# A change to a kernel

A Trainium2 kernel in raw Bass. Each change is traced through the code before it is run; then its result is given, and at the end why.

## The inputs

From the reference program:

~~~python
D_MODEL = 1024
BATCH = 1
SEQ = 512
DEPTH = 2
DEC_BATCH = 8
DEC_SEQ = 1
PAST_LEN = 2048
PAGE_SIZE = 128
N_A_LAYERS = DEPTH // 2
N_B_LAYERS = DEPTH - N_A_LAYERS
GROUP_CH = 16
N_GROUPS = D_MODEL // GROUP_CH
STATE_P = 64
DT_MIN = 0.001
DT_MAX = 0.1
N_HEADS = 16
HEAD_NOPE = 64
HEAD_ROPE = 32
HEAD_V = 64
KV_RANK = 256
Q_RANK = 384
ROPE_BASE = 10000.0
Q_BLOCK = 128
D_FF = 2816
FFN_RES = 0.5
EPS = 1e-6
NEG_BIG = -1e30
kernel_name = "yoco_s5_mla_macaron_step"
~~~

The reference program's inputs, by name, type and shape:

~~~text
x_prompt: float32 [1, 512, 1024]
x_sample: float32 [8, 1, 1024]
state_s5_re: float32 [1, 8, 64, 64]
state_s5_im: float32 [1, 8, 64, 64]
cache_ckv: float32 [160, 128, 256]
cache_kpe: float32 [160, 128, 32]
page_table: int32 [8, 16]
ffn_norm: float32 [2, 2, 1024]
ffn_w_gate: float32 [2, 2, 1024, 2816]
ffn_w_up: float32 [2, 2, 1024, 2816]
ffn_w_down: float32 [2, 2, 2816, 1024]
mix_norm: float32 [2, 1024]
s5_a_re: float32 [1, 64, 64]
s5_a_im: float32 [1, 64, 64]
s5_log_dt: float32 [1, 64]
s5_b_re: float32 [1, 64, 64, 16]
s5_b_im: float32 [1, 64, 64, 16]
s5_c_re: float32 [1, 64, 16, 64]
s5_c_im: float32 [1, 64, 16, 64]
s5_d: float32 [1, 1024]
s5_w_glu_v: float32 [1, 1024, 1024]
s5_w_glu_g: float32 [1, 1024, 1024]
mla_w_dq: float32 [1, 1024, 384]
mla_q_norm: float32 [1, 384]
mla_w_uq: float32 [1, 384, 16, 96]
mla_qn_norm: float32 [1, 64]
mla_qr_norm: float32 [1, 32]
mla_w_o: float32 [1, 1024, 1024]
kv_in_norm: float32 [1024]
kv_w_dkv: float32 [1024, 288]
kv_c_norm: float32 [256]
kv_kpe_norm: float32 [32]
kv_w_uk: float32 [256, 16, 64]
kv_w_uv: float32 [256, 16, 64]
~~~

## The kernel

This version passes the check below. Parts that the changes do not touch are left out, as marked.

~~~python
import math
from contextlib import ExitStack
import numpy as np
import concourse.bass as bass
from concourse import mybir
F32 = mybir.dt.float32
F32R = mybir.dt.float32r
I32 = mybir.dt.int32
BF16 = mybir.dt.bfloat16
ALU = mybir.AluOpType
ACT = mybir.ActivationFunctionType
AX = mybir.AxisListType
P = 128
D = 1024
KD = D // P
SEQ = 512
NB = 8
# ... lines 18 to 26 left out
NS = 64
L = 8
# ... lines 29 to 31 left out
QP = 4
NPAIR = NG // 2
NH = 16
DN = 64
DR = 32
DQ = DN + DR
DV = 64
R = 256
RT = R // P
QR = 384
QT = QR // P
PAST = 2048
PAGE = 128
NPG = PAST // PAGE
# ... lines 46 to 49 left out
HP = 32
NQ = P // HP
KB = PAST // NQ
NJ = R // DR + 1
PAIRS = tuple((2 * k, 2 * k + 1) for k in range(R // DR // 2)) + ((NJ - 1,),)
NT = len(PAIRS)
# ... lines 56 to 61 stand in the diff
G_KV, G_Q, G_C, G_D, G_QN, G_QR, G_KPE, G_ROWS = 48, 56, 59, 61, 69, 70, 71, 72
C_ID, C_MASK, C_ROT, C_BD = 0, 128, 256, 384
C_COS, C_SIN = 512, 512 + TOK
C_ST = C_SIN + TOK
C_PAR = C_ST + 64
C_IND = C_PAR + 2
C_INR = C_IND + HP + 2 * (NH // 2 - 1)
C_S32 = C_INR + HP + 4 * (NH // 4 - 1)
C_E4 = C_S32 + HP
C_SUB = C_E4 + NQ
# ... lines 72 to 76 left out
GROUPS = ((0, 1, 2, 3), (4, 5, 6, 7), (8, 9, 10))
# ... lines 78 to 155 left out
        self.kind, self.load, self.done, self.loads = [], [], [], []
# ... lines 157 to 178 left out
        self.before = [max((m for m in range(n) if self.buf[m] == self.buf[n]), default=None) for n in range(self.n)]
# ... lines 180 to 194 left out
class Chain:
    def __init__(self, eng, sem):
        self.eng, self.sem, self.n = eng, sem, 0
    def __call__(self, ins):
        self.n = self.n + 1
        ins.then_inc(self.sem, 1)
        self.eng.wait_ge(self.sem, self.n)
def yoco_step(nc, inp, out):
# ... lines 203 to 208 left out
    with ctx:
        def take(scope, *tensors):
            return [scope.enter_context(nc.sbuf_tensor(*t)) for t in tensors]
        def sem(name):
            return ctx.enter_context(nc.semaphore(name))
        with ExitStack() as s:
            ctcw, = take(s, ("ctcw", [P, 2, KD * TOK], F32))
            ctc = ctcw[:, :, KD * (TOK - SEQ):].rearrange("p r (n j c) -> p r n j c", n=NPAIR, j=L)
        xh, xl = take(ctx, ("xh", [P, KD, TOK], F32R), ("xl", [P, KD, TOK], F32R))
        x, sq, ta, tb, cst, gain, cT, kpT, ones, epsc, epsw = take(
# ... lines 219 to 221 left out
            ("epsw", [P, HP], F32))
        with ExitStack() as s:
            part, = take(s, ("part", [P, 2, KB], F32))
        sd, rstd, rstc, rbc = take(
# ... lines 226 to 231 stand in the diff
        wh = take(ctx, *[(f"wh{j}", [P, HF * P], F32R) for j in range(2)])
        wl = take(ctx, *[(f"wl{j}", [P, HF * P], F32R) for j in range(2)])
        be0, lst, pt, slot_row = take(ctx, ("be0", [P, KD, P], F32), ("lst", [P, 3, 4, NPAIR], F32), ("pt", [P, NB], I32), ("slot_row", [P, NB], I32))
        with ExitStack() as s:
            hh, hl = take(s, ("hh", [P, NF, TOK], F32R), ("hl", [P, NF, TOK], F32R))
        with ExitStack() as s:
            xof, = take(s, ("xof", [P, 7, 4, HALF], F32))
        with ExitStack() as s:
            yo, yso = take(s, ("yo", [P, 4, D], F32), ("yso", [NB, D], F32))
        with ExitStack() as s:
            xol, xoh, rw = take(s, ("xol", [P, 7, 4, HALF], F32R), ("xoh", [P, 7, 4, HALF], F32R), ("rw", [P, 2, 4 * D], F32))
        with ExitStack() as s:
# ... lines 244 to 265 left out
        with ExitStack() as s:
            qlat, qrep, snew = take(s, ("qlat", [P, RT, NB, NH], F32), ("qrep", [P, NJ, NB * NH + NH], F32),
                                    ("snew", [NB, NB, HP], F32))
            with ExitStack() as m:
                qq, chh, chl, _ = take(m, ("qq", [P, NQT, TOK], F32), ("chh", [P, RT, TOK], F32R),
                                       ("chl", [P, RT, TOK], F32R), ("after_ch", [P, AFTER_CH], F32))
                with ExitStack() as a:
                    cqf, _, cqh, cql, qsq, uk, ukT = take(
                        a, ("cqf", [P, QT, TOK], F32), ("after_cq", [P, 4 * SEQ - QT * TOK], F32), ("cqh", [P, QT, TOK], F32R), ("cql", [P, QT, TOK], F32R),
                        ("qsq", [P, 2, TOK], F32), ("uk", [P, RT, NH * DN], F32), ("ukT", [P, NH // 2, RT, P], F32))
                with ExitStack() as a:
                    qs, kk, vv, pp, pT, maskb, identb, mx, nm, sm, rs = take(
                        a, ("qs", [DQ, 4, SEQ], F32), ("kk", [DQ, 4, SEQ], F32), ("vv", [P, 2, 4, 2 * P], F32), ("pp", [P, 2, 10 * P], F32),
# ... lines 279 to 295 stand in the diff
            return (bufs[first], bufs[1 - first], third_at)[i]
        def slot_h(name, n):
            return slot_buf(name, wh, SEV[name].buf[n], third[0])
        def slot_l(name, n):
            return slot_buf(name, wl, SEV[name].buf[n], third[1])
        sum_1, sum_2, sum_3 = (be0[:, :, :].rearrange("p k m -> p (k m)"), cT[:, :, :].rearrange("p r t -> p (r t)")[:, 0:D],
# ... lines 302 to 304 left out
        lat_rows = tb[:, :, NB * HP:NB * HP + R]
        nwt, wsel = (tb[:, i, 0:NB * HP].rearrange("p (b h) -> p b h", b=NB) for i in range(2))
# ... lines 307 to 340 left out
        def pair_ps(s):
            return ps[:, turned_bank(s):turned_bank(s) + 2, :].rearrange("p a (j t k) -> p t (a j) k", t=2, k=NCH)
        def pair_of(dst, s):
# ... lines 344 to 350 stand in the diff
        parts = (sq[:, :, 0:KB], part[:, :, :])
        of = sq[:, 0, 0:NH // 2 * NB].rearrange("p (i b) -> p i b", b=NB)
        olat = sq[:, 1, 0:RT * NB * NH].rearrange("p (r b h) -> p r b h", r=RT, b=NB)
        ident = cst[:, C_ID:C_ID + P]
        cosT, sinT = cst[:, C_COS:C_COS + TOK], cst[:, C_SIN:C_SIN + TOK]
        w_in = [sem("w_in0"), sem("w_in1")]
        w_hi, w_lo, w_used = sem("w_hi"), sem("w_lo"), sem("w_used")
        x_in = [sem(f"x_in{j}") for j in range(5)]
        c_in, g_in, p_in, g_zero, filled = sem("c_in"), sem("g_in"), sem("p_in"), sem("g_zero"), sem("filled")
        id_in, gf_in, x_free = sem("ident_in"), sem("ffn_gain_in"), sem("x_free")
        g_tr, g_rdy, x_tr, x_upd, sq_rdy, ss_done = (sem(n) for n in ("g_tr", "g_rdy", "x_tr", "x_upd", "sq_rdy", "ss_done"))
        std_rdy, rstd_rdy, rb_rdy = sem("std_rdy"), sem("rstd_rdy"), sem("rb_rdy")
        xn_rdy, xh_rdy, xl_rdy = sem("xn_rdy"), sem("xh_rdy"), sem("xl_rdy")
        f_sig, f_g, f_u, f_t, f_h, f_hi, f_lo, g_sig = (sem(n) for n in ("f_sig", "f_g", "f_u", "f_t", "f_h", "f_hi", "f_lo", "g_sig"))
        m_zero, d_o2, t_in = sem("mla_zero"), sem("dec_o_head"), sem("trig_in")
        dch, ach, gch = sem("dch"), sem("ach"), sem("gch")
        pa, pd = sem("par_act"), sem("par_dve")
        s_in, s_s0, s_tr, s_u, s_z, s_w, s_e, s_ls, s_bb, s_bp, s_ctc, s_sb = (sem("s5_" + n) for n in (
            "in", "state_in", "tr", "u", "param_sb", "prepared", "param_ps", "lam_cols", "bb", "bp", "c_powers", "copied"))
        s_wb, s_x, s_xe, s_sc, s_sn, s_tp, s_ct, s_yp, s_ysp, s_y1 = (sem("s5_" + n) for n in (
            "wb", "x", "x_sb", "scan", "sample", "taps_used", "ct", "y_ps", "ys_ps", "y"))
        s_kd, s_y3, s_q5, s_q6, s_q7, s_fp, s_fe, s_fo = (sem("s5_" + n) for n in (
            "taps_d", "y_copied", "ys_out", "ys_hi", "ys_lo", "fin_ps", "fin", "fin_out"))
        k_ev, k_n, k_rot, k_rdy, k_ch, k_cl, k_op, k_oe, k_out = (sem("kv_" + n) for n in (
            "copied", "norm", "rot", "rdy", "hi", "lo", "out_ps", "out_sb", "out"))
        q_c, q_p, q_ev, q_ss, q_sd, q_rs, q_rb, q_ro, q_rot, q_rdy = (sem("q_" + n) for n in (
            "down", "tile", "copied", "ss", "std", "roots", "rb", "roped", "rot", "rdy"))
        l_in, l_tr, l_ev, l_q, l_qe, l_pe, l_s, l_rdy = (sem("lat_" + n) for n in (
            "in", "tr", "ev", "q", "q_sb", "qpe", "snew", "rdy"))
# ... lines 380 to 390 stand in the diff
        RW_0, RWSH_0, RTAP_0, RTSH_0, RNEW_0, US_0 = 16, 16, 48, [48, 64], 240, 2
        y_tr, y_sb, y_out = sem("y_tr"), sem("y_sb"), sem("y_out")
        y_sa, YA_0 = s_y3, 0
# ... lines 394 to 416 left out
        DQ0, UQ0, PR0, WO0 = at["dq"], at["uq"], at["quad"], at["wo"]
        def halves(ap):
            return ap.rearrange("p (h t) -> p h t", h=2)
        def banks(b, rows=P):
# ... lines 421 to 480 left out
        def query_cols(par):
            def part(first, width, at_):
                def of_(buf, as_read=False):
                    rows = buf[par][:, 0:QT * 4 * DQ].rearrange("p (k m) -> p k m", k=QT)
# ... lines 485 to 488 left out
            def rotary(b):
                def of_(buf, as_read=False):
                    rows = buf[par][:, 0:QT * 4 * DQ].rearrange("p (k m) -> p k m", k=QT)
# ... lines 492 to 496 left out
        def prob(i, h, t):
            w = P * (t + 1)
            if i % 2:
                at_ = (1152, 896, 512, 0)[t]
                return pp[:, h, at_:at_ + w]
            buf, at_ = ((sq, 256), (sq, 0), (tb, 0), (ta, 0))[t]
# ... lines 503 to 558 left out
        def _(sp):
# ... lines 560 to 563 left out
            def load(n, par, src, nk, width=P):
                if not (isinstance(n, int) and n < 2):
                    sp.wait_ge(w_lo, n - 1)
                sp.dma_start(raw[par][:, 0:nk * width].rearrange("p (k m) -> p k m", m=width), src).then_inc(w_in[par], 16)
# ... lines 568 to 634 left out
            sp.wait_ge(w_used, at["glu"] - 1)
            for t in (0, 2, 3):
                rows_in(t)
            sp.wait_ge(w_used, at["glu"])
# ... lines 639 to 667 left out
            sp.wait_ge(w_used, b + 1)
# ... lines 669 to 674 left out
            for j in range(4):
                sp.dma_start(raw[(KV + 2) % 2][:, 0:KD * P].rearrange("p (k r m) -> p k r m", k=KD, r=4)[:, :, j, :],
                             dkv[:, :, R:R + DR]).then_inc(w_in[(KV + 2) % 2], 16)
# ... lines 678 to 685 left out
            sp.dma_start(uk[:, :, :], inp["kv_w_uk"].rearrange("(t p) h d -> p t (h d)", p=P)).then_inc(l_in, 16)
# ... lines 687 to 689 left out
            uvd = inp["kv_w_uv"].rearrange("(t p) h d -> p t (h d)", p=P)
# ... lines 691 to 696 left out
            wo = inp["mla_w_o"][0].rearrange("(k p) f -> p k f", p=P)
# ... lines 698 to 702 left out
            def rope_rows(i):
                sp.wait_ge(q_rdy, i // 2 + 1)
                for h in range(2):
                    r0 = DN * h + DR * (i % 2)
                    sp.dma_start(qs[DN:DQ, 2 * (i % 2) + h, :], qq[r0:r0 + DR, NH // 2 + i // 2, 0:SEQ]).then_inc(a_qs[i % 2], 16)
            def latent_rows(i):
                if i == 0:
                    sp.wait_ge(l_qe, 1)
                for q in range(NQ):
                    sp.dma_start(qrep[DR * i:DR * i + DR, q:NJ - 1:NQ, 0:NB * NH],
                                 qlat[DR * q:DR * q + DR, :, :, :].rearrange("p r b h -> p r (b h)")).then_inc(d_q, 16)
# ... lines 714 to 717 left out
                sp.dma_start(kk[DN:DQ, j, :], kpT[DN:DQ, 0:SEQ]).then_inc(a_kp, 16)
            nope_rows(1)
            rope_rows(0)
            rope_rows(1)
# ... lines 722 to 735 stand in the diff
                load(WO0 + d, (WO0 + d) % 2, wo[:, :, d * P:d * P + P], KD)
            sp.wait_ge(d_ol, 1)
            load_seven("ffn11", 0)
            for d in range(KD - 2, KD):
                load(WO0 + d, (WO0 + d) % 2, wo[:, :, d * P:d * P + P], KD)
            loads_seven("ffn11", 1)
            for d0, d1 in ((0, 4), (4, 6), (6, 7), (7, 8)):
# ... lines 743 to 755 left out
        def _(act):
            own = Chain(act, ach)
            run = nc.scalar.activation
            act.dma_start(cst[:, 0:P], inp["consts"][:, 0:P]).then_inc(id_in, 16)
# ... lines 760 to 762 left out
            def hi(n, par_, width=None):
# ... lines 764 to 767 left out
                if n >= 2:
                    act.wait_ge(w_used, n - 1)
                run(wh[par_][:, 0:size], raw[par_][:, 0:size], ACT.Copy).then_inc(w_hi, 1)
            def his(n, width=None):
                hi(n, n % 2, width)
            def his_q(n):
                act.wait_ge(w_in[n % 2], slots.arrived(n))
                act.wait_ge(w_used, n - 1)
# ... lines 776 to 778 left out
            def hi_loop(n0, i, step, size):
                par_ = n0 % 2
                act.wait_ge(w_in[par_], i * (8 * step) + slots.arrived(n0))
                act.wait_ge(w_used, i * step + (n0 - 1))
# ... lines 783 to 814 left out
            def seven_hi(name, n):
# ... lines 816 to 827 left out
                else:
                    act.wait_ge(w_used, AFTER[name] - 1 + sv.buf[n])
                run(as_slot(name, slot_h(name, n), n), raw_of(name, n), ACT.Copy).then_inc(z_hi, 1)
            def seven(name):
# ... lines 832 to 839 left out
                def hidden_hi(p, c):
                    at_ = 2 * (p - GROUPS[c][0])
                    run(hid(name, c)[0][:, at_:at_ + 2, :], gbuf(p)[:, :, :], ACT.Copy).then_inc(z_hh, 1)
# ... lines 843 to 935 left out
            def kv_std():
                act.wait_ge(ss_done, SQ["kp"] + 1)
                run(sd[:, 0:QTR], ps[:, 4, 0:QTR], ACT.Sqrt, bias=epsc[:, 0:1], scale=1.0 / R)
                run(sd[:, QTR:2 * QTR], ps[:, 5, 0:QTR], ACT.Sqrt, bias=epsc[:, 0:1], scale=1.0 / DR).then_inc(std_rdy, 1)
            def kv_out():
# ... lines 941 to 943 left out
                run(cks[:, :], ps[0:NB, 5, 0:R + DR], ACT.Copy).then_inc(k_oe, 1)
# ... lines 945 to 1010 left out
            act.wait_ge(w_used, at["glu"])
# ... lines 1012 to 1024 left out
            for h in range(2):
                rows = slice(NS * h, NS * h + NS)
# ... lines 1027 to 1033 left out
            def gelu(s):
# ... lines 1035 to 1039 left out
                rows = turned_y[s % 2].rearrange("p (j q h c) -> p h q j c", j=L, q=QP, h=2)
                for h in range(2):
                    run(rows[:, h], ps[:, y_bank(s) + h, :].rearrange("p (q j c) -> p q j c", q=QP, j=L), ACT.Gelu_apprx_tanh).then_inc(xn_rdy, 1)
# ... lines 1043 to 1078 left out
            for d in range(KD):
# ... lines 1080 to 1083 left out
                act.wait_ge(w_used, g0 + 2 * d + 2)
# ... lines 1085 to 1099 left out
            act.wait_ge(w_used, KV + 3)
# ... lines 1101 to 1121 left out
            for i in range(NQT):
                g, m, tile = q_part(i)
                if i % 3 == 2:
                    act.wait_ge(w_used, UQ0 + g + 1)
# ... lines 1126 to 1146 left out
            def keys(i):
                act.wait_ge(a_k, i + 1)
                for h in range(2):
                    last = run(kk[0:DN, 2 * (i % 2) + h, :], ps[DN * h:DN * h + DN, i if i < 2 else 7, :], ACT.Copy)
                last.then_inc(a_ke, 1)
# ... lines 1152 to 1181 left out
            def weighted(i):
                act.wait_ge(a_o, i + 1)
                run(xh[:, i, 0:SEQ], ps[:, 6, :], ACT.Copy).then_inc(a_oh, 1)
            for n in range(NSS):
# ... lines 1186 to 1192 stand in the diff
                if i >= 1:
                    weighted(i - 1)
                probs(i, 0)
                if more:
                    softmax(i + 1, 1)
                if i + 2 < NH // 2:
                    keys(i + 2)
                probs(i, 2)
                if more:
# ... lines 1202 to 1205 left out
            def cache_out(b):
                act.wait_ge(d_o, b + 1)
                run(ob[:, b, :], ps[:, 5 + b % 2, 0:R], ACT.Copy).then_inc(d_oe, 1)
            for b in range(NB):
                act.wait_ge(d_s, (b + 1) * NT)
                for a in range(2):
                    run(parts[a], ps[:, 2 * a:2 * a + 2, :], ACT.Copy).then_inc(d_c, 1)
                if b >= 1:
                    cache_out(b - 1)
                act.wait_ge(d_m, b + 1)
# ... lines 1216 to 1221 stand in the diff
            for j in range(2):
                act.wait_ge(w_in[(WO0 + j) % 2], slots.arrived(WO0 + 2 + j))
                run(w4h[:, j, :], raw[(WO0 + j) % 2][:, 0:KD * P], ACT.Copy).then_inc(w_hi, 1)
                if j == 0:
                    cache_out(NB - 1)
            act.wait_ge(d_l, 1)
            run(lat_rows, ps[:, 5, :].rearrange("p (g l) -> p g l", g=NB // NQ), ACT.Copy).then_inc(d_le, 1)
            act.wait_ge(d_of, 1)
            run(xh[:, :, SEQ:TOK], of[:, :, :], ACT.Copy).then_inc(d_oh, 1)
            for d in range(KD):
                if d < 2:
                    n = WO0 + 4 + d
                    act.wait_ge(w_in[n % 2], slots.arrived(n))
                    act.wait_ge(w_used, WO0 + d + 1)
# ... lines 1236 to 1240 left out
                elif d == KD - 1:
                    high_freed("ffn11", "wo")
                    act.wait_ge(x_upd, UPD["wo"] + KD)
# ... lines 1244 to 1247 left out
        def _(dve):
            own = Chain(dve, dch)
            V = nc.vector
# ... lines 1251 to 1257 left out
            def los(n, width=None):
                lo(n, n % 2, width)
# ... lines 1260 to 1272 left out
            def rms(n, dst=rstd, cols=QTR):
                dve.wait_ge(std_rdy, n)
                V.reciprocal(dst[:, 0:cols], sd[:, 0:cols]).then_inc(rstd_rdy, 1)
# ... lines 1276 to 1281 left out
            def low(name, k, at_):
                g = GAIN[name]
                dve.wait_ge(xh_rdy, at_ + 1)
# ... lines 1285 to 1319 left out
            V.reciprocal(prm(7), prm(21)).then_inc(pd, 1)
# ... lines 1321 to 1328 left out
            def seven(name):
# ... lines 1330 to 1347 left out
                def hidden_lo(p, c, half):
                    h_, l_ = hid(name, c)
                    at_ = 2 * (p - GROUPS[c][0]) + half
                    dve.wait_ge(z_hh, Z["hh"] + p + 1)
                    tt(l_[:, at_, :], gbuf(p)[:, half, :], h_[:, at_, :], ALU.subtract).then_inc(z_hl, 1)
# ... lines 1353 to 1520 left out
            def ffn_first():
                rms_row("ffn00", lambda: los(2))
                for half in range(2):
                    for f in range(HF * half, HF * half + HF):
                        n, j = 2 * f + KD * half, f % 2
                        dve.wait_ge(w_used, n + 1)
# ... lines 1527 to 1529 left out
                        dve.wait_ge(w_used, n + 2)
# ... lines 1531 to 1540 left out
                    for d in range(KD):
# ... lines 1542 to 1546 left out
                        dve.wait_ge(w_used, n + 1)
# ... lines 1548 to 1618 left out
            dve.wait_ge(w_used, at["glu"])
# ... lines 1620 to 1695 left out
            for k in range(RT):
                dve.wait_ge(w_used, KV + k + 1)
# ... lines 1698 to 1701 left out
            dve.wait_ge(w_used, KV + 3)
# ... lines 1703 to 1706 left out
            def latent(k):
                dve.wait_ge(w_used, DQ0 + k + 1)
# ... lines 1709 to 1745 left out
            V.reciprocal(rstc[:, 0:P], sd[:, 0:P]).then_inc(q_rs, 1)
# ... lines 1747 to 1750 left out
            def values(q, part):
                if part and q != 1:
                    dve.wait_ge(w_used, PR0 + q + 1)
# ... lines 1754 to 1806 left out
            maximum(0, 0)
            for n in range(1, NSS):
                maximum(0, n)
                normalise(0, n - 1)
# ... lines 1811 to 1827 stand in the diff
                    maximum(i + 1, 0)
                else:
# ... lines 1830 to 1837 stand in the diff
                if more:
                    maximum(i + 1, 1)
                    normalise(i + 1, 0)
                    maximum(i + 1, 2)
                probs(i, 3)
                if more:
# ... lines 1844 to 1851 left out
                if more:
# ... lines 1853 to 1855 left out
            for k in range(2, NT):
                turned(0, k)
            def wide_lo(j):
                dve.wait_ge(w_hi, WO0 + 3 + j)
                tt(w4l[:, j, :], raw[(WO0 + j) % 2][:, 0:KD * P], w4h[:, j, :], ALU.subtract).then_inc(w_lo, 1)
            for b in range(NB):
# ... lines 1862 to 1867 stand in the diff
                if b + 1 < NB:
                    for k in range(BEFORE_MAX, NT):
                        turned(b + 1, k)
                if b == 1:
                    dve.wait_ge(l_rdy, 1)
                    eye = ident[0:NB, 0:NB].unsqueeze(2).to_broadcast([NB, NB, HP])
                    own(tt(own_w[:, :, :], snew[:, :, :], eye, ALU.mult))
                    own(V.tensor_reduce(own_s[:, :], own_w[:, :, :].rearrange("p b h -> p h b"), AX.X, ALU.add))
            dve.wait_ge(d_rt, 1)
            copy(mrow[:, :, :], ps[0:NB, 0, 0:P].rearrange("p (q h) -> p q h", q=NQ))
            own(copy(lrow[:, :, :], ps[0:NB, 0, P:2 * P].rearrange("p (q h) -> p q h", q=NQ)))
            own(V.tensor_reduce(grow1[:, :], mrow[:, :, :].rearrange("p q h -> p h q"), AX.X, ALU.max))
            own(tt(grow1[:, :], grow1[:, :], own_s[:, :], ALU.max))
            tt(nrow[:, :], own_s[:, :], grow1[:, :], ALU.subtract)
            tt(mrow[:, :, :], mrow[:, :, :], grow1[:, :].unsqueeze(1).to_broadcast([NB, NQ, HP]), ALU.subtract).then_inc(d_w, 1)
            dve.wait_ge(d_we, 1)
# ... lines 1884 to 1889 left out
            tt(own_w[:, :, :], nrow[:, :].unsqueeze(1).to_broadcast([NB, NB, HP]), eye, ALU.mult).then_inc(d_ws, 1)
            wide_lo(0)
            dve.wait_ge(d_wp, 1)
            tt(wsel[:, :, :], cst[:, C_S32:C_S32 + HP].unsqueeze(1).to_broadcast([P, NB, HP]),
               ps[:, 4, 0:NB].unsqueeze(2).to_broadcast([P, NB, HP]), ALU.mult).then_inc(d_fin, 1)
            own(copy(nwt[:, :, :], ps[:, 0, NB * HP:2 * NB * HP].rearrange("p (b h) -> p b h", b=NB)))
            wide_lo(1)
            dve.wait_ge(d_l, 2)
            new = ta[:, 0, 0:NB * NH].rearrange("p (b h) -> p b h", b=NB)
            dve.wait_ge(d_fin, 1)
# ... lines 1900 to 1904 left out
            last.then_inc(d_fin, 1)
# ... lines 1906 to 1909 left out
            last.then_inc(d_of, 1)
            dve.wait_ge(d_oh, 1)
            tt(xl[:, :, SEQ:TOK], of[:, :, :], xh[:, :, SEQ:TOK], ALU.subtract).then_inc(d_ol, 1)
            for d in range(KD):
# ... lines 1914 to 1919 left out
                elif d == KD - 1:
                    dve.wait_ge(x_upd, UPD["wo"] + d)
                    for k in range(KD - 1):
                        low("ffn11", k, GEN["ffn11"] + k)
                dve.wait_ge(w_used, WO0 + d + 1)
# ... lines 1925 to 1929 left out
            dve.wait_ge(x_upd, UPD["wo"] + KD)
# ... lines 1931 to 1933 left out
        def _(pe):
            mm = nc.tensor.matmul
            def product(n, par_, nk, srcs, bank, width=P, ready=None, first=True, last=True, free=False, each=None):
# ... lines 1937 to 1951 left out
                got.then_inc(w_used, 1)
# ... lines 1953 to 1974 left out
            pe.wait_ge(id_in, 16)
# ... lines 1976 to 2001 left out
            def seven(name):
# ... lines 2003 to 2042 left out
                def first_tiles():
# ... lines 2044 to 2056 left out
                    else:
                        pe.wait_ge(x_upd, {"ffn01": UPD["glu"], "ffn11": UPD["wo"]}[name] + KD - 1)
# ... lines 2059 to 2129 left out
            def kv_turn():
# ... lines 2131 to 2138 left out
                turn(ps[0:NB, 5, R:R + DR], kpT[0:DR, SEQ:TOK], DR).then_inc(k_op, 1)
# ... lines 2140 to 2305 left out
            def states_of(s):
                pe.wait_ge(s_sc, 2 * s + 2)
                bank = y_bank(s)
                for r in range(2):
                    for q in range(QP):
                        for h, e in ((0, 0), (1, 1), (0, 1), (1, 0)):
                            rows, n = slice(NS * h, NS * h + NS), QP * (2 * s + e) + q
# ... lines 2313 to 2371 left out
            gate_part(0, KD - 2, KD).then_inc(w_used, 1)
            pe.wait_ge(w_lo, g0 + 2)
            gate_part(1, 0, KD).then_inc(w_used, 1)
# ... lines 2375 to 2409 left out
            def query(i):
# ... lines 2411 to 2425 left out
                got.then_inc(w_used if i % 3 == 2 else q_p, 1)
            def mean_squares(i):
                g, m, tile = q_part(i)
                bank, at_ = (5, C_INR + 4 * (NH // 4 - 1 - g)) if m == 2 else (4, C_IND + 2 * (NH // 2 - 1 - tile))
# ... lines 2430 to 2443 left out
            def key_weights(i):
                pe.wait_ge(q_ro, i // 2 + 1)
                if i == 0:
                    pe.wait_ge(l_in, 16)
# ... lines 2448 to 2466 left out
            def keys(i):
                q, par_ = i // 2, (PR0 + i // 2) % 2
                pe.wait_ge(w_lo, PR0 + q + 1)
                if i == 0:
                    pe.wait_ge(k_cl, RT)
                if i >= 2:
                    pe.wait_ge(a_ke, i)
                    pe.wait_ge(a_ve, 3 if i == 2 else i)
                for r in range(RT):
                    for m, (w, c) in enumerate(terms):
                        at_ = 2 * r * P + (i % 2) * P
                        got = mm(ps[:, i if i < 2 else 7, :], w[par_][:, at_:at_ + P], c[:, r, 0:SEQ],
                                 start=r == 0 and m == 0, stop=r == RT - 1 and m == 2)
                got.then_inc(a_k, 1)
            def values(q, part):
                par_ = (PR0 + q) % 2
                if q == 1:
                    pe.wait_ge(w_lo, PR0 + 2)
# ... lines 2485 to 2488 left out
                for t in range(2):
                    rows = slice((2 * part + t) * P, (2 * part + t + 1) * P)
                    for r in range(RT):
                        for m, (w, c) in enumerate(terms):
                            at_ = (RT + r) * 2 * P
                            got = mm(ps[:, bank, t * 2 * P:(t + 1) * 2 * P], c[:, r, rows], w[par_][:, at_:at_ + 2 * P],
                                     start=r == 0 and m == 0, stop=r == RT - 1 and m == 2, skip_group_check=True)
                    if part == 1 and t == 1 and q != 1:
                        got.then_inc(w_used, 1)
                    elif t == 1:
                        got.then_inc(a_v, 1)
            def scores(i, n):
# ... lines 2501 to 2512 left out
                for h in range(2):
# ... lines 2514 to 2516 left out
                    if (i, n, h) == (2, 2, 0):
                        got.then_inc(w_used, 1)
# ... lines 2519 to 2534 left out
            def weighted(i):
# ... lines 2536 to 2541 left out
                for kb_ in range(4):
                    for h in range(2):
                        at_ = (i % 2) * P + DV * h
# ... lines 2545 to 2555 left out
            def decode_roots():
# ... lines 2557 to 2559 left out
                for i in range(NQT):
                    w, r0, at_ = (DN, 2 * i, 2 * NB) if i < NH // 2 else (DR, 4 * (i - NH // 2), 3 * NB)
# ... lines 2562 to 2595 left out
            new_scores()
            for n in range(NSS):
                scores(0, n)
                if n % 2:
# ... lines 2600 to 2606 stand in the diff
                pe.wait_ge(d_t, b * NT + k + 1)
                for j in PAIRS[k]:
                    group = slice(HP * (j % NQ), HP * (j % NQ) + HP)
                    for i in range(NQ):
                        rows = slice(DR * i, DR * i + DR)
                        got = mm(ps[group, i, :], qrep[rows, j, NH * b:NH * b + HP], (kbT if j == NJ - 1 else cbT[:, j, :])[rows, :],
                                 start=j < NQ, stop=j >= NJ - 1 - NQ, skip_group_check=True)
                got.then_inc(d_s, 1)
            for i in range(NH // 2):
                more = i + 1 < NH // 2
                if more:
# ... lines 2618 to 2640 left out
            def wo_half(d, half, k0, k1):
                pe.wait_ge(w_lo, WO0 + d + 1)
                hi_, lo_ = (wh[(WO0 + d) % 2], wl[(WO0 + d) % 2]) if d < 2 else (w4h[:, d - 2], w4l[:, d - 2])
                for k in range(k0, k1):
                    for m, (w, srcs_) in enumerate(((hi_, (xh, xl)), (lo_, (xh,)))):
                        for s, src in enumerate(srcs_):
                            got = mm(ps[:, WO_BANK[d][half], 0:HALF], w[:, k * P:k * P + P], src[:, k, half * HALF:half * HALF + HALF],
                                     start=k == 0 and m == 0 and s == 0, stop=k == KD - 1 and m == 1)
                if half == 1:
                    got.then_inc(w_used, 1)
            def cache_weighted(b):
                pe.wait_ge(d_pe, b + 1)
                if b >= 2:
                    pe.wait_ge(d_oe, b - 1)
                elif b == 1:
# ... lines 2656 to 2662 stand in the diff
                for a in range(2):
                    pe.wait_ge(d_c, 2 * b + a + 1)
                    for c in range(NQ):
                        dst = ps[HP * c:HP * c + HP, SUM_BANK, :].rearrange("p (m i k) -> p m i k", m=NQ, i=NQ)[:, :, 2 * a:2 * a + 2, :]
                        got = mm(dst, cst[:, C_S32:C_S32 + HP], parts[a][:, :, P * c:P * c + P].rearrange("p i (m k) -> p m i k", m=NQ),
                                 start=True, stop=True, skip_group_check=True)
                got.then_inc(d_sum, 1)
            def cache_probs(b):
                pe.wait_ge(d_e, b + 1)
                if b >= 1:
                    pe.wait_ge(d_pe, b)
                for m in range(NQ):
                    got = turn(ps[:, 4, m * P:m * P + P], pb[:, m * P:m * P + P])
                got.then_inc(d_pt2, 1)
# ... lines 2677 to 2690 left out
            turn(ps[0:NB, 0, P:2 * P], lb[:, :]).then_inc(d_rt, 1)
# ... lines 2692 to 2694 left out
            pe.wait_ge(d_ws, 1)
            turn(ps[:, 4, 0:NB], mrow[:, :, :].rearrange("p q h -> p (q h)"), NB)
            mm(ps[:, 0, NB * HP:2 * NB * HP], ones[0:NB, :], own_w[:, :, :].rearrange("p b h -> p (b h)"), start=True, stop=True).then_inc(d_wp, 1)
            wo_half(1, 0, 3, 6)
            pe.wait_ge(d_fin, 1)
            pe.wait_ge(d_oe, NB)
            for g in range(NB // NQ):
                for c in range(NQ):
                    got = mm(ps[HP * c:HP * c + HP, 5, g * R:g * R + R], wsel[:, NQ * g + c, :], ob[:, NQ * g + c, :],
                             start=True, stop=True, skip_group_check=True)
            got.then_inc(d_l, 1)
            wo_half(1, 0, 6, KD)
            pe.wait_ge(d_le, 1)
            for r in range(RT):
                for g in range(NB // NQ):
                    got = turn(ps[:, 5 + r, g * P:g * P + P], lat_rows[:, g, r * P:r * P + P])
# ... lines 2711 to 2717 stand in the diff
                             start=r == 0, stop=r == RT - 1, skip_group_check=True)
            got.then_inc(d_o2, 1)
            wo_half(3, 0, 0, KD)
            pe.wait_ge(d_ol, 1)
            for d in range(KD):
                if d < 4:
                    wo_half(d, 1, 0, KD)
                else:
                    pe.wait_ge(x_upd, UPD["wo"] + d - 1)
                    product(WO0 + d, (WO0 + d) % 2, KD, X, 2 * (d % 2), free=d == KD - 1)
# ... lines 2728 to 2731 left out
        def _(pool):
# ... lines 2733 to 2738 left out
            rows = [(0, 32, inp["ffn_norm"].rearrange("l s (k p) -> (l s k) p", p=P)),
# ... lines 2740 to 2748 left out
            for j in range(4):
                pool.dma_start(grow[G_QR:G_QR + 1, j * DR:j * DR + DR], inp["mla_qr_norm"]).then_inc(g_in, 16)
                pool.dma_start(grow[G_KPE:G_KPE + 1, j * DR:j * DR + DR],
                              inp["kv_kpe_norm"].rearrange("(a p) -> a p", a=1)).then_inc(g_in, 16)
            for c in range(SUBS):
                pool.dma_start(pt[c:P:SUBS, :], inp["page_table"].rearrange("b g -> g b"), allow_slow_non_contiguous=True).then_inc(d_pt, 16)
# ... lines 2755 to 2788 left out
            for r in range(2):
                for h in range(2):
                    rows = slice(NS * h, NS * h + NS)
# ... lines 2792 to 2859 left out
            pool.dma_start(out[6][0].rearrange("(t p) r -> p t r", p=P), cko[:, :, 0:R]).then_inc(k_out, 16)
            pool.dma_start(out[7][0].rearrange("(t p) r -> p t r", p=P), cko[:, :, R:R + DR]).then_inc(k_out, 16)
            pool.dma_start(out[8][:, 0, :], cks[:, 0:R]).then_inc(k_out, 16)
            pool.dma_start(out[9][:, 0, :], cks[:, R:R + DR]).then_inc(k_out, 16)
# ... lines 2864 to 2866 left out
            pool.wait_ge(d_pt, 16 * SUBS)
            pool.wait_ge(c_in, 48)
            own(G.tensor_scalar(slot_row[:, :], pt[:, :], float(SUBS), cst[:, C_SUB:C_SUB + 1], ALU.mult, ALU.add))
# ... lines 2870 to 2899 stand in the diff
       "ffn_norm", "ffn_w_gate", "ffn_w_up", "ffn_w_down", "mix_norm",
       "s5_a_re", "s5_a_im", "s5_log_dt", "s5_b_re", "s5_b_im", "s5_c_re", "s5_c_im", "s5_d", "s5_w_glu_v", "s5_w_glu_g",
       "mla_w_dq", "mla_q_norm", "mla_w_uq", "mla_qn_norm", "mla_qr_norm", "mla_w_o",
       "kv_in_norm", "kv_w_dkv", "kv_c_norm", "kv_kpe_norm", "kv_w_uk", "kv_w_uv"]
OUTS = [(1, SEQ, D), (NB, 1, D), (1, 1, NG, NS), (1, 1, NG, NS), (1, NB, NG, NS), (1, NB, NG, NS),
        (1, SEQ, R), (1, SEQ, DR), (NB, 1, R), (NB, 1, DR)]
def kernel(**inputs):
# ... lines 2907 to 2911 left out
    inp = {name: nc.dram_tensor(name, a.shape, mybir.dt.from_np(a.dtype), kind="ExternalInput").ap()
# ... lines 2913 to 2917 left out
~~~

## The check

Each version is built for the chip and then run in the instruction-level simulator with its race detector on. The run must end, and the outputs must be finite and agree with the reference within bounds. A version can fail by a data race, a semaphore race, a deadlock, NaN or inf, wrong values, a read of memory that it has not written, or a refusal by the build. The simulator fills memory that was never written with NaN and refuses most reads of bytes that still belong to an earlier tile. The race detector takes semaphore waits and drains, with what follows from them, as order. Queue order serves between TensorE's matmuls and transposes, except in the row-tile case below; on another engine it does not order a compute instruction's write after an earlier compute instruction's read, whatever the distance. It also counts as data races, when nothing orders them, two engines on one PSUM bank and 32-partition quadrant, reads included; two matmuls from different row tiles of one tiling mode into one bank and quadrant; and two Pool instructions in which different Q7 cores both read or both write the same 16 partitions, the cores being counted from each operand's start partition. A wait on an engine's compute instruction covers its earlier compute instructions. Most reads of SBUF or PSUM bytes last written under another tensor's name are refused, padding included.

## Change 1, to the kernel above

~~~diff
--- before.py
+++ after.py
@@ -56,6 +56,8 @@
 WO_BANK = ((1, 4), (7, 0), (2, 5), (3, 6))
 SUM_BANK = 7
 BEFORE_MAX = 3
+CACHE_AT = (0, 1, 2, 3, 0, 1, 3, 0)
+CACHE_TURN = tuple(CACHE_AT[:b + 1].count(at_) for b, at_ in enumerate(CACHE_AT))
 NEG = -1e30
 G_FFN = [[0, 8], [16, 24]]
 G_MIX = [32, 40]
@@ -226,6 +228,8 @@
             ctx, ("sd", [P, 2 * QTR], F32), ("rstd", [P, QTR], F32), ("rstc", [P, 2 * QTR], F32), ("rbc", [P, TOK], F32))
         with ExitStack() as s:
             third = take(s, *[(f"third{j}", [P, HF * P], F32R) for j in range(2)])
+        with ExitStack() as s:
+            cbw, = take(s, ("cbw", [P, NPG, R], F32))
         raw = take(ctx, *[(f"raw{j}", [P, HF * P], F32) for j in range(2)])
         with ExitStack() as s:
             _, ush = take(s, ("before_ush", [P, 512], F32), ("ush", [P, NG, NCH], F32))
@@ -279,17 +283,18 @@
                         ("pT", [P, 2, 10 * P], F32), ("maskb", [P, P], BF16), ("identb", [P, P], BF16),
                         ("mx", [P, 2, 4, 2], F32), ("nm", [P, 2, 4, 2], F32), ("sm", [P, 2, 4, 2], F32), ("rs", [P, 2, 4, 2], F32))
             with ExitStack() as m:
-                w4h, w4l = take(m, ("w4h", [P, 2, KD * P], F32R), ("w4l", [P, 2, KD * P], F32R))
-            with ExitStack() as m:
                 cb0, kb0, cb1, kb1 = take(m, ("cb0", [P, NPG, R], F32), ("kb0", [P, NPG, DR], F32),
                                           ("cb1", [P, NPG, R], F32), ("kb1", [P, NPG, DR], F32))
-                cbT, cb2, mb, nmb, lb, ob, mrow, lrow, grow1, nrow, trow, own_s, own_w = take(
-                    m, ("cbT", [P, NJ - 1, KB], F32), ("cb2", [P, NPG, R], F32), ("mb", [P, NB], F32), ("nmb", [P, NB], F32),
+                cbT, = take(m, ("cbT", [P, NJ - 1, KB], F32))
+                with ExitStack() as a:
+                    w4h, w4l = take(a, ("w4h", [P, 2, KD * P], F32R), ("w4l", [P, 2, KD * P], F32R))
+                cb2, mb, nmb, lb, ob, mrow, lrow, grow1, nrow, trow, own_s, own_w = take(
+                    m, ("cb2", [P, NPG, R], F32), ("mb", [P, NB], F32), ("nmb", [P, NB], F32),
                     ("lb", [P, NB], F32), ("ob", [P, NB, R], F32),
                     ("mrow", [NB, NQ, HP], F32), ("lrow", [NB, NQ, HP], F32), ("grow1", [NB, HP], F32),
                     ("nrow", [NB, HP], F32), ("trow", [NB, HP], F32), ("own_s", [NB, HP], F32), ("own_w", [NB, NB, HP], F32))
-                kb2 = be0[:, :, :].rearrange("p k m -> p (k m)")[:, 0:NPG * DR].rearrange("p (g e) -> p g e", g=NPG)
-                cb, kb = [cb0, cb1, cb2], [kb0, kb1, kb2]
+                kb2, kb3 = (be0[:, :, :].rearrange("p k m -> p (k m)")[:, NPG * DR * i:NPG * DR * (i + 1)].rearrange("p (g e) -> p g e", g=NPG) for i in range(2))
+                cb, kb = [cb0, cb1, cbw, cb2], [kb0, kb1, kb2, kb3]
         ps = ctx.enter_context(nc.psum_tensor("ps", [P, 8, 512], F32))
         def slot_buf(name, bufs, i, third_at):
             first = AFTER[name] % 2
@@ -344,7 +349,7 @@
             return dst[:, 2 * s:2 * s + 2, 0:SEQ].rearrange("p t (j k) -> p t j k", k=NCH)
         row_rstd = rbc[:, 3 * P:3 * P + NCH]
         same, own_step = row_tmp[:, 0, 0:GC], row_tmp[:, 1, KD * GC:KD * GC + L]
-        uv = cb[2][:, :, :].rearrange("p g r -> p (g r)")[:, 0:RT * NH * DV].rearrange("p (t m) -> p t m", t=RT)
+        uv = cb1[:, :, :].rearrange("p g r -> p (g r)")[:, 0:RT * NH * DV].rearrange("p (t m) -> p t m", t=RT)
         pb = ta[:, 0, 0:KB]
         pbT = ta[:, 1, 0:NQ * P].rearrange("p (m q) -> p m q", m=NQ)
         kbT = tb[:, 0, 0:KB]
@@ -380,11 +385,12 @@
         a_k, a_ke, a_v, a_ve, a_mk, a_s, a_m, a_e, a_p, a_t, a_te, a_to, a_o, a_oh, a_ol, a_kp = (sem("att_" + n) for n in (
             "k", "k_sb", "v", "v_sb", "mask", "s", "max", "exp", "p", "tr", "tr_a", "tr_d", "o", "oh", "ol", "kpe"))
         a_qs = [sem("att_qs0"), sem("att_qs1")]
-        d_in, d_kin = [sem(f"dec_in{j}") for j in range(3)], [sem(f"pool_in{j}") for j in range(3)]
-        d_uv, d_pt, d_t, d_s, d_m, d_e, d_pt2, d_pe, d_o, d_oe, d_rt, d_w, d_we, d_ws, d_wp, d_l, d_fin, d_of, d_oh, d_ol = (
-            sem("dec_" + n) for n in ("uv", "pt", "tr", "s", "max", "exp", "p_tr", "p_sb", "o", "o_sb", "rows",
+        d_in, d_kin = [sem(f"dec_in{j}") for j in range(4)], [sem(f"pool_in{j}") for j in range(4)]
+        d_uv, d_q, D_UV_0, D_Q_0 = id_in, l_in, 16, 16
+        d_pt, d_t, d_s, d_m, d_e, d_pt2, d_pe, d_o, d_oe, d_rt, d_w, d_we, d_ws, d_wp, d_l, d_fin, d_of, d_oh, d_ol = (
+            sem("dec_" + n) for n in ("pt", "tr", "s", "max", "exp", "p_tr", "p_sb", "o", "o_sb", "rows",
                                       "logw", "w", "w_norm", "w_ps", "lat_ps", "fin", "of", "oh", "ol"))
-        d_le, d_q, d_c, d_sum = sem("dec_lat_rows"), sem("dec_q_rows"), sem("dec_parts"), sem("dec_sum")
+        d_le, d_c, d_sum = sem("dec_lat_rows"), sem("dec_parts"), sem("dec_sum")
         r_in, RI_0 = [sem("s5_rows_in0"), sem("s5_rows_in1"), x_in[3], x_in[4]], [0, 0, 16, 16]
         r_out, R_0 = [s_in, p_in], [64, 48]
         r_w, r_wsh, r_tap, r_tsh, r_new, s_us = x_in[2], gf_in, c_in, [x_in[4], c_in], g_in, g_tr
@@ -722,14 +728,14 @@
             for i in range(2, NH // 2):
                 if i % 2 == 0 and i // 2 + 1 < NH // 4:
                     load_quad(i // 2 + 1)
-                elif i % 2 == 0:
-                    load(WO0, WO0 % 2, wo[:, :, 0:P], KD)
                 sp.wait_ge(a_s, (i - 1) * NSS)
                 nope_rows(i)
                 rope_rows(i)
                 if i - 2 < NQ:
                     latent_rows(i - 2)
-            load(WO0 + 1, (WO0 + 1) % 2, wo[:, :, P:2 * P], KD)
+            sp.wait_ge(d_o, CACHE_AT.index(2) + 1)
+            for d in range(2):
+                load(WO0 + d, (WO0 + d) % 2, wo[:, :, d * P:d * P + P], KD)
             sp.wait_ge(d_o, NB - 2)
             sp.dma_start(uv[:, :, :], uvd).then_inc(d_uv, 16)
             for d in range(2, KD - 2):
@@ -1186,7 +1192,7 @@
                 softmax(0, n)
             for i in range(NH // 2):
                 more = i + 1 < NH // 2
-                if i % 2 == 0 and more:
+                if i in (0, 2):
                     his(PR0 + i // 2 + 2)
                 if more:
                     softmax(i + 1, 0)
@@ -1216,6 +1222,8 @@
                 run(pb, ps[:, SUM_BANK, :], ACT.Exp, bias=nmb[:, b:b + 1], scale=SCALE, accum_out=lb[:, b:b + 1]).then_inc(d_e, 1)
                 act.wait_ge(d_pt2, b + 1)
                 run(pbT[:, :, :], ps[:, 4, :].rearrange("p (m q) -> p m q", m=NQ), ACT.Copy).then_inc(d_pe, 1)
+                if b in (4, 5):
+                    his(WO0 + b - 4)
             act.wait_ge(d_w, 1)
             run(mrow[:, :, :], mrow[:, :, :], ACT.Exp, scale=SCALE)
             run(nrow[:, :], nrow[:, :], ACT.Exp, scale=SCALE).then_inc(d_we, 1)
@@ -1811,17 +1819,17 @@
             normalise(0, NSS - 1)
             def turned(b, k):
                 if k == 0:
-                    dve.wait_ge(d_in[b % 3], (b // 3 + 1) * 16)
+                    dve.wait_ge(d_in[CACHE_AT[b]], CACHE_TURN[b] * 16)
                 elif k == NT - 1:
-                    dve.wait_ge(d_kin[b % 3], (b // 3 + 1) * 16)
+                    dve.wait_ge(d_kin[b % 4], (b // 4 + 1) * 16)
                 if b >= 1:
                     dve.wait_ge(d_s, (b - 1) * NT + k + 1)
                 if k == NT - 1:
-                    V.transpose(kbT, kb[b % 3][:, :, :].rearrange("p s e -> p (s e)")).then_inc(d_t, 1)
+                    V.transpose(kbT, kb[b % 4][:, :, :].rearrange("p s e -> p (s e)")).then_inc(d_t, 1)
                 else:
                     j0, j1 = PAIRS[k][0], PAIRS[k][-1] + 1
                     V.transpose(cbT[:, j0:j1, :].rearrange("p j (s k) -> p j s k", k=DR),
-                                cb[b % 3][:, :, DR * j0:DR * j1].rearrange("p s (j e) -> p j s e", e=DR)).then_inc(d_t, 1)
+                                cb[CACHE_AT[b]][:, :, DR * j0:DR * j1].rearrange("p s (j e) -> p j s e", e=DR)).then_inc(d_t, 1)
             for i in range(NH // 2):
                 more = i + 1 < NH // 2
                 if more:
@@ -1830,8 +1838,8 @@
                     turned(0, 0)
                 if i == 0:
                     values(1, 0)
-                if i in (1, 2, 4, 6):
-                    los(PR0 + (i + 1) // 2 + (2 if i > 1 else 1))
+                if i in (1, 2):
+                    los(PR0 + 1 + i)
                 if i >= 1:
                     weighted(i - 1)
                 probs(i, 1)
@@ -1862,6 +1870,9 @@
                 if b + 1 < NB:
                     for k in range(BEFORE_MAX):
                         turned(b + 1, k)
+                else:
+                    los(WO0)
+                    los(WO0 + 1)
                 dve.wait_ge(d_sum, b + 1)
                 own(V.tensor_reduce(mb[:, b:b + 1], ps[:, SUM_BANK, :], AX.X, ALU.max))
                 ts(nmb[:, b:b + 1], mb[:, b:b + 1], -SCALE, None, ALU.mult).then_inc(d_m, 1)
@@ -2600,7 +2611,7 @@
                     values(1, n // 2)
             def cache_scores(b, k):
                 if b == 0 and k == 0:
-                    pe.wait_ge(d_q, 16 * NQ * NQ)
+                    pe.wait_ge(d_q, D_Q_0 + 16 * NQ * NQ)
                     pe.wait_ge(a_e, NH // 2 * NSS)
                 if b >= 1 and k == 0:
                     pe.wait_ge(d_c, 2 * b)
@@ -2656,7 +2667,7 @@
                     pe.wait_ge(a_ol, NH // 2)
                 for m in range(NQ):
                     for c in range(NQ):
-                        got = mm(ps[HP * c:HP * c + HP, 5 + b % 2, 0:R], pbT[:, m, HP * c:HP * c + HP], cb[b % 3][:, NQ * c + m, :],
+                        got = mm(ps[HP * c:HP * c + HP, 5 + b % 2, 0:R], pbT[:, m, HP * c:HP * c + HP], cb[CACHE_AT[b]][:, NQ * c + m, :],
                                  start=m == 0, stop=m == NQ - 1, skip_group_check=True)
                 got.then_inc(d_o, 1)
             def score_sums(b):
@@ -2711,7 +2722,7 @@
             got.then_inc(d_l, 1)
             wo_half(2, 0, 0, KD)
             pe.wait_ge(d_fin, 2)
-            pe.wait_ge(d_uv, 16)
+            pe.wait_ge(d_uv, D_UV_0 + 16)
             for i in range(NH // 2):
                 for r in range(RT):
                     got = mm(ps[:, 0, 16 * i:16 * i + 16], uv[:, r, i * P:i * P + P], olat[:, r, :, 2 * i:2 * i + 2],
@@ -2870,30 +2881,30 @@
             def rows_of(b):
                 return bass.IndirectOffsetOnAxis(ap=slot_row[:, b:b + 1], axis=0)
             def keys(b):
-                j = b % 3
-                if b >= 3:
-                    pool.wait_ge(d_t, NT * (b - 2))
+                j = b % 4
+                if b >= 4:
+                    pool.wait_ge(d_t, NT * (b - 3))
                 pool.indirect_dma_start(kb[j][:, :, :].rearrange("p s e -> p (s e)"), None,
                                         inp["cache_kpe"].rearrange("n (u s) e -> (n u) (s e)", s=SLOT), rows_of(b)).then_inc(d_kin[j], 16)
             def pages(b):
-                j = b % 3
+                j = CACHE_AT[b]
                 if b == 0:
                     pool.wait_ge(a_qs[0], 64 * (NH // 4))
                     pool.wait_ge(a_qs[1], 64 * (NH // 4))
                 elif b == 1:
                     pool.wait_ge(a_ve, NH // 2)
                 elif b == 2:
+                    pool.wait_ge(w_used, WO0)
+                elif b == 3:
                     pool.wait_ge(a_ol, NH // 2)
                 else:
-                    pool.wait_ge(d_o, b - 2)
+                    pool.wait_ge(d_o, {4: 1, 5: 2, 6: 4, 7: 5}[b])
                 pool.indirect_dma_start(cb[j][:, :, :].rearrange("p s r -> p (s r)"), None,
                                         inp["cache_ckv"].rearrange("n (u s) r -> (n u) (s r)", s=SLOT), rows_of(b)).then_inc(d_in[j], 16)
             for b in range(NB):
                 pages(b)
-                if b < 2:
+                if b < 3:
                     keys(b)
-                if b == 1:
-                    keys(2)
                 if 2 <= b < NB - 1:
                     keys(b + 1)
 INS = ["x_prompt", "x_sample", "state_s5_re", "state_s5_im", "cache_ckv", "cache_kpe", "page_table",
~~~

### Trace

1. The diff, hunk by hunk.
 - `CACHE_AT`, `CACHE_TURN`: a table of page buffer per batch and a turn count.
 - `cbw`: a 16-page tile overlaid where `raw` starts.
 - `w4h`/`w4l`: moved from the `cb0` address to the `cb2` address. `kb2`, `kb3` are halves of `be0`, and `cb` and `kb` have four entries.
 - `uv`: now a view of `cb1`.
 - Semaphores: `d_in`, `d_kin` go from 3 to 4 each; `d_uv` becomes `id_in` and `d_q` becomes `l_in`, each with base 16.
 - SP: the loads of WO0 and WO0+1 are delayed until `d_o` reaches 3.
 - ACT: `his` is cut to i = 0, 2, with `his(WO0 + b - 4)` added in decode trips 4 and 5.
 - DVE: `turned` indices and waits change; `los` is cut to i = 1, 2, with two `los` in trip 7.
 - PE: waits and the `cb` index change.
 - Pool: the waits and order of `keys` and `pages` change.

2. Turn counts. CACHE_AT is (0,1,2,3,0,1,3,0), so CACHE_TURN is (1,1,1,1,2,2,2,3). DMA increments on `d_in[0]` come from b = 0, 4, 7, giving 16, 32, 48; on `d_in[3]` from b = 3, 6, giving 16, 32. `turned` waits for exactly these. CACHE_AT.index(2)+1 is 3. The generator reads a module global, which is legal.

3. Buffer reuse by `pages`. b=4 takes buffer 0 from b=0 and waits d_o 1. b=5 takes 1 from b=1 and waits 2. b=6 takes 3 from b=3 and waits 4. b=7 takes 0 from b=4 and waits 5. `d_o` counts `cache_weighted`, whose inputs follow from `d_s`, and each score matmul waits `d_t`, so the DVE transposes of that batch are covered too. All four are exact. Two in-flight DMAs never share one `d_in`, since the second waits for the consumer of the first.

4. Keys. `keys(b)` for b≥4 waits `d_t >= NT*(b-3)`: keys(4) waits NT, the end of batch 0, and keys(7) waits 4·NT, the end of batch 3. The transposes are emitted in batch order by one engine. Issue order on Pool is pages0, keys0, pages1, keys1, pages2, keys2, keys3, pages3, keys4, up to pages6, keys7, pages7; each batch gets its keys once. `kb2` is elements 0..511 and `kb3` 512..1023 of `be0`, which has 8·128 = 1024. Other late users of `be0` are left out; the printed `sum_1` shares its line with `cT`, whose bytes hold latents by this phase.

5. What does `cbw` overlay? HF is 11, so `raw[j]` is 1408·4 = 5632 bytes, two being 11264. `cbw` is 16·256·4 = 16384. The next lasting allocation after `raw` is `wh`, so `cbw` covers raw0, raw1 and the first 5120 bytes of wh0. Its writer, `pages(2)`, waits `w_used >= WO0`. Is that every use? PR0..PR0+3 are the four quads and WO0 is PR0+4: the old `his` trips 0, 2, 4, 6 gave PR0+2..PR0+5, the last two being WO0 and WO0+1. The passing `hi(WO0+1)` overwrote the buffer of quad PR0+3 after the same `w_used >= WO0`, so that count stands for that quad's last weight read. The ACT and DVE reads of `raw` precede `w_lo`, for which PE waits before using the slot. No write of `raw` comes between, because SP now holds WO0. The region is quiet.

6. The return of `raw`. SP waits `d_o >= 3`, hence `cache_weighted(2)` and all of `turned(2)`, then loads WO0 and WO0+1. `load` also waits w_lo of WO0-1 and WO0, which the los of PR0+2 and PR0+3 (trips 1 and 2) supply. ACT then writes `wh` after `w_in`, which carries the `d_o` order. wo_half reads k·P up to 1024 elements, all freshly written under `raw` or `wh`, so stale cbw bytes are not read through another name. Writing `cbw` in full by the indirect DMA likewise precedes its reads.

7. Does the delayed load block anything? ACT trip 4 waits for WO0, which needs d_o 3, which needs d_pe 3 from ACT trip 2 and d_oe 1. Both are earlier in ACT's stream. DVE's `los(WO0)` in trip 7 needs `w_hi` from ACT trips 4 and 5; ACT gets there without anything DVE does after that los. SP then waits d_o 6, puts out `uv`, and load WO0+2 waits w_lo WO0+1 from the los in trip 7. The first `wo_half` call is left out, but its bank, WO_BANK[0][0] = 1, is a score bank until batch 7 has been copied. If it sits inside trip 7, DVE's los precede the `d_sum` wait and need nothing from that PE work. No cycle appears.

8. Pool order. pages(2) needs w_used WO0, reached in prompt attention, and pages(3) needs a_ol 8, also from attention. pages(6) at d_o 4 and keys(7) at 4·NT need earlier batches only. Nothing circular.

9. `w4h`/`w4l`: 2·1024·4 = 8192 bytes each, 16384 together, exactly `cb2`, since `cbT` ends where both start. `cb2` last serves b=6. ACT's `cache_out(6)` in trip 7 waits d_o 7 before ACT's write of w4h, and wide_lo follows `w_hi`. `mb`, `ob` and the rest after `cb2` are outside. Batch 7 uses cb0, which w4 no longer touches, so a late `cache_weighted(7)` is safe.

10. `uv` in `cb1`: 2·1024 elements of 4096. SP writes it after d_o 6, hence after b=5, the last user of buffer 1. PE reads after id_in 32.

11. Shared semaphores. On `id_in`, the printed increment is one consts DMA of 16; the uv increment follows d_o 6, long after PE's `wait_ge(id_in, 16)`. On `l_in`, the uk DMA gives 16; `key_weights(0)` waits 16. `latent_rows(0)` waits `l_qe`, which comes from the latent queries built on those key weights, so its increments follow that wait. The total is 16 + 256 = 272, and PE waits D_Q_0 + 256, the full count. The Trainium skill's DMA page says only the full count proves all data landed; that is what is waited for. Any other uses of both names are in left-out lines. The semaphore total is unchanged: 3+3+2 = 8 against 4+4.

12. w_hi and w_lo order: ACT emits PR0+2, PR0+3, WO0, WO0+1, then the wide pair; DVE emits the same order, so thresholds WO0+3+j still name the right slot. DVE's los in trips 1 and 2 are PR0+2 and PR0+3, as before.

13. Weighing. No fault is met. The riskiest access is the page DMA into `cbw` over `raw` and wh0, closed by `pool.wait_ge(w_used, WO0)` before it and `sp.wait_ge(d_o, CACHE_AT.index(2) + 1)` after it. What remains is unseen uses of `be0`, `id_in` and `l_in`. The forecast is a pass.

Verdict before the run: it passes the check (chance of passing: 86 in 100).

### Result

The version failed with a data race.

~~~text
RaceCondition: Single-core race (core 0)
WRITE(rw) without proper synchronization with prior op READ(w4h) which is PE instruction #12612, but this WRITE is only synchronized with PE instructions through #12610. The current op is SDMA packets on HWDGE queue of SP (qSPDynamicHW) engines 0,1,2,3,4,5,6,7,8,9,10,11,12,13,14,15 (#256 on engine 0).
Prior Instruction I-19642 :  PE Matmult out=[dt.float32@ps_set+1536:[[4096, 128], [1, 260]]] in=[dt.float32r@xl_set:[[4160, 128], [1, 260]], dt.float32r@w4h_set+1024:[[2048, 128], [1, 128]]] start_tensor_calc=False stop_tensor_calc=False tile_size=(128, 128) tile_position=(0, 0) 
Current Instruction I-439 :  SP DMACopy wait:S[s5_param_sb]>=192 out=[dt.float32@rw_set:[[8192, 128], [256, 8], [1, 256]]] in=[dt.float32@ffn_w_gate_set+8650752:[[2816, 128], [360448, 8], [1, 256]]] queue=qSPDynamicHW mode=Copy oob_is_err=True cce_op=AluOpType.bypass single_packet=False ant_dge_precooked=True  update:S[x_in0]+=16
~~~

## Trying a fix

The prior read is PE #12612, a matmul on `w4h` from element 1024 into bank 3: `wo_half(3, 0, 0, KD)`. The write is SP's first `load_seven("ffn11", 0)` DMA into `rw`, ordered only through PE #12610 by `sp.wait_ge(d_ol, 1)`. From their common base (assuming no lasting tile in left-out lines), `rw` covers bytes 58240 to 91007. The change moved `w4h`/`w4l` from 7232, under `xol`, to 60480 to 76863, inside `rw`. `d_ol` follows `d_o2`, while the d = 2 and 3 products end later, `wo_half(2, 1)` and `wo_half(3, 1)` included. A repair that keeps the new layout must order the load after both. `wo_half(3, 1)` brings `w_used` to `WO0 + 4`; waiting for that keeps the new layout, which frees buffer 0 for batch 7.

~~~diff
--- before.py
+++ after.py
@@ -742,4 +742,5 @@
                 load(WO0 + d, (WO0 + d) % 2, wo[:, :, d * P:d * P + P], KD)
             sp.wait_ge(d_ol, 1)
+            sp.wait_ge(w_used, WO0 + 4)
             load_seven("ffn11", 0)
             for d in range(KD - 2, KD):
~~~

`w_used` at `WO0 + 4` covers every PE read of `w4h` and `w4l`, and the DVE and ACT accesses precede them through `w_lo`. SP has already issued the loads through `WO0 + 5`, and PE needs nothing later from SP to reach that count, so no cycle arises. No space or semaphore is added. The remaining risk is a later hidden fault in left-out uses of `be0` or the final feed-forward tiles; it weighs little. Chance of passing: 88 in 100.

The patched version passed the check.

The run confirms that making SP wait for `w_used` at `WO0 + 4` removes the race and adds no deadlock; the patched version was not run on a chip. It cures the fault and keeps the whole change. What it gives up is the overlap of the first "ffn11" loads with `wo_half(3, 0, 0, KD)` and the second-half products of tiles 0 to 3, and that of the loads of `WO0 + 6` and `WO0 + 7` behind them with the later of those products. No other printed place needs mending.

## Why change 1 failed

The rule is that a write into overlaid bytes must be ordered after the last use of the earlier tenant, whatever the tile's name. It is the checker's, shown by the message. Before the change the weight pair lay clear of `rw`, so the `d_ol` wait was enough. A chip is exposed too: the Trainium skill's architecture overview has the engines synchronize only through semaphores, so weights still to be read could be overwritten.

The trace in hindsight. Step 9 went wrong by omission: its ranges and decode waits hold, but it compared the new place only with `cb2` ("16384 together, exactly `cb2`") and with decode batches. It never looked at the tenants of the other overlay scopes. Step 5 asked what lies under `cbw` outside its own scope; no step asked it for `w4h`.

The printed scope that holds `("rw", [P, 2, 4 * D], F32)` behind `xol` and `xoh` was enough, if the left-out lines hold no lasting tile, to see that `rw` encloses both tiles. SP's `load_seven("ffn11", 0)` directly after its `d_ol` wait, against the `wo_half(d, 1, 0, KD)` calls that PE makes after its own `d_ol` wait, shows the missing order.

Step 13's "No fault is met" fails with step 9. So do its choice of the `cbw` DMA as the riskiest access and its list of what remains, which leaves out the new place of `w4h`.

To carry over. When a tile moves inside an overlaid SBUF region, add up its new byte range against every sibling scope at that base. For each tenant found there, check at every change from one to the other that the new one's writes into the shared bytes are ordered after the old one's last use before the change.
